# A change to a kernel

A Trainium2 kernel in Tile. Each change is traced through the code before it is run; then its result is given, and at the end why.

## The inputs

From the reference program:

~~~python
D_MODEL = 1024
BATCH = 1
SEQ = 512
DEPTH = 1
N_MEM = 256
XATTN_HEADS = 4
XATTN_HEAD_DIM = D_MODEL // XATTN_HEADS
D_FF = 2816
GLA_HEADS = 4
GLA_DK = 64
GLA_DV = 128
GLA_KEY_W = GLA_HEADS * GLA_DK
GLA_VAL_W = GLA_HEADS * GLA_DV
GATE_RANK = 16
GATE_TAU = 16.0
CHUNK = 64
CONV_W = 512
CONV_K = 3
D_MIX = GLA_VAL_W + CONV_W
EPS = 1e-6
IN_SPLITS = (GLA_KEY_W, GLA_KEY_W, GLA_VAL_W, GLA_VAL_W, GATE_RANK, GATE_RANK,
             CONV_W, CONV_W, CONV_W)
D_IN = sum(IN_SPLITS)
kernel_name = "hybrid_gla_shortconv_macaron_memxattn"
_drawn_inputs = setup_inputs
def setup_inputs(seed: int = 0) -> dict:
    key = jax.random.key(seed)
    ks = iter(jax.random.split(key, 40))
    def dense(shape, fan_in):
        return jax.random.normal(next(ks), shape, jnp.float32) * (fan_in ** -0.5)
    def gain(shape):
        return 1.0 + 0.02 * jax.random.normal(next(ks), shape, jnp.float32)
    def small(shape, scale=0.02, offset=0.0):
        return offset + scale * jax.random.normal(next(ks), shape, jnp.float32)
    L = DEPTH
    return {
        "x": jax.random.normal(next(ks), (BATCH, SEQ, D_MODEL), jnp.float32),
        "mem": jax.random.normal(next(ks), (BATCH, N_MEM, D_MODEL), jnp.float32),
        "ffn1_norm": gain((L, D_MODEL)),
        "ffn1_w_gate": dense((L, D_MODEL, D_FF), D_MODEL),
        "ffn1_w_up": dense((L, D_MODEL, D_FF), D_MODEL),
        "ffn1_w_down": dense((L, D_FF, D_MODEL), D_FF),
        "mix_norm": gain((L, D_MODEL)),
        "w_in": dense((L, D_MODEL, D_IN), D_MODEL),
        "gate_fwd_w": dense((L, GATE_RANK, GLA_KEY_W), GATE_RANK),
        "gate_fwd_b": small((L, GLA_KEY_W), 0.5, 1.0),
        "gate_bwd_w": dense((L, GATE_RANK, GLA_KEY_W), GATE_RANK),
        "gate_bwd_b": small((L, GLA_KEY_W), 0.5, 1.0),
        "gla_norm": gain((L, GLA_VAL_W)),
        "conv_w": dense((L, CONV_K, CONV_W), CONV_K),
        "conv_b": small((L, CONV_W)),
        "w_out": dense((L, D_MIX, D_MODEL), D_MIX),
        "xattn_norm": gain((L, D_MODEL)),
        "mem_norm": gain((L, D_MODEL)),
        "xattn_w_q": dense((L, D_MODEL, D_MODEL), D_MODEL),
        "xattn_w_kv": dense((L, D_MODEL, 2 * D_MODEL), D_MODEL),
        "xattn_w_o": dense((L, D_MODEL, D_MODEL), D_MODEL),
        "ffn2_norm": gain((L, D_MODEL)),
        "ffn2_w_gate": dense((L, D_MODEL, D_FF), D_MODEL),
        "ffn2_w_up": dense((L, D_MODEL, D_FF), D_MODEL),
        "ffn2_w_down": dense((L, D_FF, D_MODEL), D_FF),
        "final_norm": gain((D_MODEL,)),
    }
def setup_inputs(seed=0):
    import zlib
    import numpy as np
    out = dict(_drawn_inputs(seed))
    spreads = {}
    factors = {'ffn1_norm': 4.826,
     'gate_bwd_w': 2.696,
     'gla_norm': 8.0,
     'conv_b': 5.562,
     'xattn_norm': 8.0,
     'mem_norm': 8.0,
     'ffn2_norm': 8.0,
     'final_norm': 2.805}
    for name, (base, spread) in spreads.items():
        noise = np.random.default_rng([zlib.crc32(name.encode()), seed]).standard_normal(out[name].shape)
        drawn = base * np.exp(spread * noise) if base else spread * noise
        out[name] = __import__('jax').numpy.asarray(drawn.astype(out[name].dtype))
    for name, factor in factors.items():
        out[name] = (out[name] * factor).astype(out[name].dtype)
    return out
~~~

## The kernel

This version passes the check below.

~~~python
from contextlib import ExitStack
import concourse.bass as bass
import concourse.tile as tile
from concourse import mybir
from concourse.masks import make_identity
from concourse._compat import with_exitstack
F32 = mybir.dt.float32
F32R = mybir.dt.float32r
I32 = mybir.dt.int32
AF = mybir.ActivationFunctionType
ALU = mybir.AluOpType
AX = mybir.AxisListType
P = 128
T = 512
D = 1024
KD = D // P
DFF = 2816
KF = DFF // P
NM = 256
EPS = 1e-6
H = 4
NCH = 8
WARM = 10
AHEAD = 150
@with_exitstack
def layer_kernel(ctx: ExitStack, tc: tile.TileContext, t: dict, outT: bass.AP):
    nc = tc.nc
    const = ctx.enter_context(tc.tile_pool(name="const", bufs=1))
    resid = ctx.enter_context(tc.tile_pool(name="resid", bufs=1))
    wpool = ctx.enter_context(tc.tile_pool(name="wpool", bufs=2))
    act = ctx.enter_context(tc.tile_pool(name="act", bufs=1))
    tmp = ctx.enter_context(tc.tile_pool(name="tmp", bufs=2))
    small = ctx.enter_context(tc.tile_pool(name="small", bufs=2))
    psum = ctx.enter_context(tc.tile_pool(name="psum", bufs=8, space=bass.MemoryType.PSUM))
    def after(later, earlier):
        tc.add_manual_dep(later.ins, earlier.ins.name,
                          mybir.DependencyInfo(mybir.DependencyClass.NoSync, mybir.DependencyReason.DATA),
                          reason="order of the activation tables")
    def bank(name):
        return psum.tile([P, T], F32, tag="bank", name=name)
    def big(name, dt=F32):
        return act.tile([P, T], dt, tag="big", name=name, bufs=44)
    def unit(src, n, name):
        raw = wpool.tile([P, n], F32, tag="raw", name=f"raw_{name}", bufs=4)
        hi = wpool.tile([P, n], F32R, tag="whi", name=f"whi_{name}", bufs=3)
        lo = wpool.tile([P, n], F32R, tag="wlo", name=f"wlo_{name}", bufs=3)
        if src is not None:
            with tc.high_priority(AHEAD):
                nc.sync.dma_start(raw, src)
                wsplit(raw, hi, lo, slice(0, n))
            return hi, lo
        return raw, hi, lo
    def wsplit(raw, hi, lo, c):
        nc.scalar.activation(hi[:, c], raw[:, c], AF.Copy)
        nc.vector.tensor_tensor(lo[:, c], raw[:, c], hi[:, c].bitcast(F32), ALU.subtract)
    def mm3(ps, whi, wlo, xhi, xlo, start, stop):
        nc.tensor.matmul(ps, lhsT=whi, rhs=xhi, start=start, stop=False)
        nc.tensor.matmul(ps, lhsT=whi, rhs=xlo, start=False, stop=False)
        nc.tensor.matmul(ps, lhsT=wlo, rhs=xhi, start=False, stop=stop)
        tick()
    pend = []
    def tick():
        if pend:
            pend.pop(0)()
    def flush():
        while pend:
            pend.pop(0)()
    def mm_cols(ps, w, x, ks, first=True, last=True, tok=slice(0, T)):
        whi, wlo = w
        for n, (kw, kx) in enumerate(ks):
            c = slice(kw * P, (kw + 1) * P)
            mm3(ps, whi[:, c], wlo[:, c], x[kx][0][:, tok], x[kx][1][:, tok],
                first and n == 0, last and n == len(ks) - 1)
    ALL = [(k, k) for k in range(KD)]
    ones = const.tile([P, P], F32, name="ones")
    nc.gpsimd.memset(ones, 1.0)
    mhalf = const.tile([P, 4], F32, name="mhalf")
    nc.gpsimd.memset(mhalf, -0.5)
    first_table = small.tile([P, 4], F32, tag="warm", name="first_table", bufs=1)
    nc.scalar.activation(first_table, mhalf, AF.Silu)
    wps = bank("warm")
    for i in range(WARM):
        nc.tensor.matmul(wps[:, 0:P], lhsT=ones, rhs=ones, start=(i == 0), stop=(i == WARM - 1))
    onesr = const.tile([P, P], F32R, name="onesr")
    nc.scalar.activation(onesr, ones, AF.Copy)
    ident = const.tile([P, P], F32, name="ident")
    make_identity(nc, ident)
    gains = const.tile([P, 6, KD], F32, name="gains")
    headc = const.tile([P, 2 * H], F32, name="headc")
    convc = const.tile([P, 4, 4], F32, name="convc")
    G1, GMIX, GXA, GMEM, G2, GFIN = range(6)
    x = [resid.tile([P, T], F32, name=f"x{d}") for d in range(KD)]
    xs = [(resid.tile([P, T], F32R, name=f"xh{d}"), resid.tile([P, T], F32R, name=f"xl{d}"))
          for d in range(KD)]
    def split(src, hi, lo):
        nc.scalar.activation(hi, src, AF.Copy)
        nc.vector.tensor_tensor(lo, src, hi.bitcast(F32), ALU.subtract)
    def scaled_split(src, g, hi, lo):
        nc.scalar.activation(hi, src, AF.Copy, scale=g)
        nc.vector.scalar_tensor_tensor(lo, src, g, hi.bitcast(F32), ALU.mult, ALU.subtract)
    def rstd_tok(sq, n, width, name):
        ps = bank(f"rt_{name}")
        r = small.tile([P, n], F32, tag="rt", name=f"r_{name}", bufs=3)
        def one(i, m):
            nc.tensor.matmul(ps[:, i:i + 1], lhsT=sq[m][:, i * P:(i + 1) * P], rhs=ones[:, 0:1],
                             start=(i == 0 and m == 0), stop=(i == n - 1 and m == len(sq) - 1), skip_group_check=True)
        def rest():
            ms = small.tile([P, n], F32, tag="ms", name=f"ms_{name}")
            nc.vector.tensor_scalar(ms, ps[:, 0:n], 1.0 / width, EPS, ALU.mult, ALU.add)
            nc.gpsimd.tensor_tensor(r, ms, mhalf[:, 0:n], ALU.pow)
        todo = [[lambda i=i, m=m: one(i, m) for i in range(n)] for m in range(len(sq))]
        todo[-1].append(rest)
        return r, todo
    def spread(r, n, name, parts=2):
        flush()
        if parts == 1:
            ps = bank(f"sp_{name}")[:, 0:n * P]
            dg = tmp.tile([P, T], F32, tag="sq", name=f"dg_{name}", bufs=2)[:, 0:n * P]
            nc.vector.tensor_tensor(dg.rearrange("p (i c) -> p i c", c=P), ident.unsqueeze(1).broadcast_to([P, n, P]),
                                    r.unsqueeze(2).broadcast_to([P, n, P]), ALU.mult)
            nc.tensor.matmul(ps, lhsT=ones, rhs=dg, start=True, stop=True)
            return ps
        ps = bank(f"sp_{name}")[:, 0:n * P]
        rh = small.tile([P, n], F32R, tag="rh", name=f"rh_{name}")
        rl = small.tile([P, n], F32R, tag="rl", name=f"rl_{name}")
        nc.vector.tensor_copy(rh, r)
        nc.vector.tensor_tensor(rl, r, rh.bitcast(F32), ALU.subtract)
        for m, part in enumerate((rh, rl)):
            dg = tmp.tile([P, T], F32R, tag="sq", name=f"dg_{name}{m}", bufs=2)[:, 0:n * P]
            nc.vector.tensor_tensor(dg.rearrange("p (i c) -> p i c", c=P), ident.unsqueeze(1).broadcast_to([P, n, P]),
                                    part.bitcast(F32).unsqueeze(2).broadcast_to([P, n, P]), ALU.mult)
            nc.tensor.matmul(ps, lhsT=onesr, rhs=dg, start=(m == 0), stop=(m == 1))
        return ps
    class Norm:
        def __init__(self, gi, name):
            self.gi, self.name = gi, name
            self.ssq = tmp.tile([P, T], F32, tag="ssq", name=f"ssq_{name}", bufs=1)
        def scale(self, d):
            if self.gi != GFIN:
                scaled_split(x[d], gains[:, self.gi, d:d + 1], xs[d][0], xs[d][1])
        def square(self, d):
            if d == 0:
                nc.scalar.activation(self.ssq, x[d], AF.Square)
            else:
                sq = tmp.tile([P, T], F32, tag="sq", name=f"sq_{self.name}{d}", bufs=2)
                nc.scalar.activation(sq, x[d], AF.Square)
                nc.gpsimd.tensor_tensor(self.ssq, self.ssq, sq, ALU.add)
        def add(self, d):
            self.scale(d)
            self.square(d)
        def tok(self):
            self.r, todo = rstd_tok([self.ssq], 4, D, self.name)
            pend.extend(todo[0])
            return self.r
        def rows(self):
            ps = spread(self.r, 4, self.name)
            rstd = tmp.tile([P, T], F32, tag="rstd", name=f"rstd_{self.name}", bufs=1)
            nc.scalar.copy(rstd, ps)
            return rstd
    DOWN = ((0, 8), (8, 15), (15, KF))
    def first_units(wgu, norm):
        g, u = unit(None, D, "ga0"), unit(None, D, "ua0")
        for k in range(0, KD, 2):
            c = slice(k * P, (k + 2) * P)
            for d in (k, k + 1):
                nc.sync.dma_start(x[d], t["xT"][d * P:(d + 1) * P, :])
                if d == k:
                    nc.sync.dma_start(g[0][:, c], wgu[0, 0][:, c])
                else:
                    nc.sync.dma_start(u[0][:, c], wgu[0, 1][:, c])
        for k in range(0, KD, 2):
            c = slice(k * P, (k + 2) * P)
            norm.scale(k)
            wsplit(*g, c)
            wsplit(*u, c)
            norm.scale(k + 1)
        return g[1:], u[1:]
    def ffn(wgu, wd, norm, nxt, name, first=None):
        hs = []
        rstd = None
        def finish(f, pg, pu):
            a = tmp.tile([P, T], F32, tag="fa", name=f"fa_{name}{f}")
            nc.vector.tensor_tensor(a, pg, rstd, ALU.mult)
            s = tmp.tile([P, T], F32, tag="fs", name=f"fs_{name}{f}")
            nc.scalar.activation(s, a, AF.Silu)
            b = tmp.tile([P, T], F32, tag="fb", name=f"fb_{name}{f}")
            nc.vector.tensor_tensor(b, pu, rstd, ALU.mult)
            h = tmp.tile([P, T], F32, tag="fh", name=f"fh_{name}{f}")
            nc.gpsimd.tensor_tensor(h, s, b, ALU.mult)
            hh, hl = big(f"hh_{name}{f}", F32R), big(f"hl_{name}{f}", F32R)
            split(h, hh, hl)
            hs.append((hh, hl))
        waiting = []
        wait = 1 if first is None else 2
        for f in range(KF):
            pg, pu = bank(f"pg_{name}{f}"), bank(f"pu_{name}{f}")
            if f == 0 and first is not None:
                g, u = first
                for k in range(KD):
                    mm_cols(pg, g, xs, [(k, k)], k == 0, k == KD - 1)
                    mm_cols(pu, u, xs, [(k, k)], k == 0, k == KD - 1)
                for d in range(KD):
                    norm.square(d)
            else:
                if f == wait:
                    norm.tok()
                mm_cols(pg, unit(wgu[f, 0], D, f"g{name}{f}"), xs, ALL)
                flush()
                mm_cols(pu, unit(wgu[f, 1], D, f"u{name}{f}"), xs, ALL)
                if f == wait:
                    rstd = norm.rows()
            waiting.append((f, pg, pu))
            if rstd is not None:
                for w in waiting:
                    finish(*w)
                waiting = []
        for d in range(KD):
            us = [unit(wd[d, :, k0 * P:k1 * P], (k1 - k0) * P, f"d{name}{d}{k0}") for k0, k1 in DOWN]
            if nxt is None and d == KD - 1:
                finale(us, hs)
                return
            ps = bank(f"pd_{name}{d}")
            for u, (k0, k1) in zip(us, DOWN):
                mm_cols(ps, u, hs, [(k - k0, k) for k in range(k0, k1)], k0 == 0, k1 == KF)
            nc.vector.scalar_tensor_tensor(x[d], ps, 0.5, x[d], ALU.mult, ALU.add)
            (nxt or nf).add(d)
    def finale(us, hs):
        last = KD - 1
        half = T // 2
        toks = [slice(i * half, (i + 1) * half) for i in range(2)]
        sq = [tmp.tile([P, T], F32, tag="sq", name=f"sq_f{i}", bufs=2)[:, 0:half] for i in range(2)]
        parts = [rstd_tok([nf.ssq[:, tok], sq[i]], half // P, D, f"f{i}") for i, tok in enumerate(toks)]
        for i, tok in enumerate(toks):
            y = [tmp.tile([P, T], F32, tag=("fa", "fb", "fs", "fh")[d], name=f"y{d}_{i}") for d in range(KD // 2)]
            def gain(d, tok=tok, y=y):
                nc.scalar.activation(y[d // 2][:, (d % 2) * half:(d % 2 + 1) * half], x[d][:, tok], AF.Copy,
                                     scale=gains[:, GFIN, d:d + 1])
            def out(i=i, tok=tok, y=y):
                ps = spread(parts[i][0], half // P, f"f{i}", 1)
                for d in range(KD // 2):
                    nc.vector.tensor_tensor(y[d].rearrange("p (e c) -> p e c", c=half),
                                            y[d].rearrange("p (e c) -> p e c", c=half),
                                            ps.unsqueeze(1).broadcast_to([P, 2, half]), ALU.mult)
                    nc.sync.dma_start(outT[2 * d * P:2 * (d + 1) * P, tok].rearrange("(e p) c -> p e c", p=P),
                                      y[d].rearrange("p (e c) -> p e c", c=half))
            for d in range(last):
                gain(d)
            ps = bank(f"pd_f{i}")[:, 0:half]
            if i == 0:
                pend.extend([lambda: None] * 10 + parts[0][1][0] + parts[1][1][0])
            for u, (k0, k1) in zip(us, DOWN):
                mm_cols(ps, u, hs, [(k - k0, k) for k in range(k0, k1)], k0 == 0, k1 == KF, tok)
            nc.vector.scalar_tensor_tensor(x[last][:, tok], ps, 0.5, x[last][:, tok], ALU.mult, ALU.add)
            nc.vector.tensor_tensor(sq[i], x[last][:, tok], x[last][:, tok], ALU.mult)
            gain(last)
            if i == 0:
                pend.extend([lambda: None] * 3 + parts[0][1][1] + [lambda: None] * 7 + [out])
            else:
                flush()
                for f in parts[1][1][1]:
                    f()
                out()
    nc.scalar.dma_start(gains, t["gains"])
    n1 = Norm(G1, "n1")
    first = first_units(t["w1gu"], n1)
    nmix = Norm(GMIX, "nmix")
    ffn(t["w1gu"], t["w1d"], n1, nmix, "a", first)
    win = t["win"]
    NP = H // 2
    DIRS = range(2)
    nc.sync.dma_start(headc, t["headc"])
    nc.sync.dma_start(convc, t["convc"])
    gbias = const.tile([P, 2 * NP], F32, name="gbias")
    for r in DIRS:
        for hh in range(2):
            nc.sync.dma_start(gbias[hh * 64:(hh + 1) * 64, r * NP:(r + 1) * NP],
                              t["headc"][r * 64:(r + 1) * 64, hh:H:2])
    gatew = big("gatew")[0:32, :]
    for r in DIRS:
        nc.sync.dma_start(gatew[:, r * NP * P:(r + 1) * NP * P].rearrange("p (h c) -> p h c", c=64),
                          t["gatew"].rearrange("p (h r c) -> p r h c", r=2, c=64)[:, r])
    gh, gl = big("gh", F32R)[0:32, :], big("gl", F32R)[0:32, :]
    split(gatew, gh, gl)
    mraw = [big(f"mraw{i}") for i in range(KD // 2)]
    for i in range(KD // 2):
        nc.sync.dma_start(mraw[i], t["memT"][i])
    mf = const.tile([P, P], F32, name="mf")
    mb = const.tile([P, P], F32, name="mb")
    nc.gpsimd.memset(mf, 1.0)
    nc.gpsimd.memset(mb, 1.0)
    nc.gpsimd.affine_select(mf, mf, pattern=[[1, P]], compare_op=ALU.is_ge, fill=0.0, base=0, channel_multiplier=-1)
    nc.gpsimd.affine_select(mb, mb, pattern=[[-1, P]], compare_op=ALU.is_ge, fill=0.0, base=0, channel_multiplier=1)
    nc.gpsimd.memset(mf[0:64, 64:128], 0.0)
    nc.gpsimd.memset(mb[64:128, 0:64], 0.0)
    rst = [big(f"rst{r}") for r in DIRS]
    for r, first_of in enumerate((0, 63)):
        nc.gpsimd.memset(rst[r], 1.0)
        nc.gpsimd.memset(rst[r][:, first_of:T:64], 0.0)
    VK = {0: (256, 4), 1: (288, 3)}
    vps = {}
    def vz(part, at=None, then=None):
        width, per = VK[part]
        for i in range(4):
            if part == 0:
                if i % 2 == 0:
                    vb = bank(f"vps0{i}")
                vps[0, i] = vb[:, (i % 2) * width:(i % 2 + 1) * width]
            else:
                vps[1, i] = bank(f"vps1{i}")[:, 0:width]
        for j, src in enumerate(win[f"v{part}"]):
            n = min(per, KD - j * per)
            whi, wlo = unit(src[:, 0:n * width], n * width, f"wv{part}{j}")
            for kk in range(n):
                k = j * per + kk
                if k == at:
                    then()
                c = slice(kk * width, (kk + 1) * width)
                for i in range(4):
                    tk = slice(i * P, (i + 1) * P)
                    st = k == 0 and (part == 1 or i % 2 == 0)
                    for m, (xv, wv) in enumerate(((0, whi), (0, wlo), (1, whi))):
                        nc.tensor.matmul(vps[part, i], lhsT=xs[k][xv][:, tk], rhs=wv[:, c], start=st and m == 0,
                                         stop=(k == KD - 1 and m == 2), skip_group_check=True)
                    tick()
    vz(1, 4, nmix.tok)
    rtok = nmix.r
    v = [big(f"v{i}") for i in range(4)]
    zn = small.tile([P, 4, 32], F32, tag="zn", name="zn", bufs=1)
    flush()
    for i in range(4):
        nc.vector.tensor_scalar_mul(zn[:, i, :], vps[1, i][:, 256:288], rtok[:, i:i + 1])
    rstd = nmix.rows()
    for i in range(4):
        nc.vector.tensor_scalar_mul(v[i][:, 256:512], vps[1, i][:, 0:256], rtok[:, i:i + 1])
    q2 = [big(f"q2_{j}") for j in range(NP)]
    k2 = [big(f"k2_{j}") for j in range(NP)]
    def qk(dst, key, j, sc, between=None):
        ps = bank(f"{key}ps{j}")
        w = unit(win[key][j], D, f"w{key}{j}")
        mm_cols(ps, w, xs, ALL[:4], True, False)
        if between:
            between()
        mm_cols(ps, w, xs, ALL[4:], False, True)
        nc.vector.scalar_tensor_tensor(dst[j], ps, sc, rstd, ALU.mult, ALU.mult)
    zh = tmp.tile([32, T], F32R, tag="fa", name="zh")
    zl = tmp.tile([32, T], F32R, tag="fa", name="zl")
    def turn_z():
        zps = bank("zps")
        for i in range(4):
            nc.tensor.transpose(zps[0:32, i * P:(i + 1) * P], zn[:, i, :], ident)
        nc.scalar.copy(zh, zps[0:32, :])
        nc.vector.tensor_tensor(zl, zps[0:32, :], zh.bitcast(F32), ALU.subtract)
    GT = [(r, j) for j in range(NP) for r in DIRS]
    lgs, ts, lns = {}, {}, []
    def gates():
        for r, j in GT:
            ps = bank(f"gps{r}{j}")
            n = r * NP + j
            c = slice(n * P, (n + 1) * P)
            mm3(ps, gh[:, c], gl[:, c], zh, zl, True, True)
            ta = big(f"ta{r}{j}")
            nc.scalar.activation(ta, ps, AF.Abs, bias=gbias[:, n:n + 1])
            mn = big(f"mn{r}{j}")
            nc.vector.tensor_scalar(mn, ps, gbias[:, n:n + 1], 0.0, ALU.add, ALU.min)
            lgs[r, j] = mn
            ts[r, j] = ta
        exps = [nc.scalar.activation(ts[g], ts[g], AF.Exp, scale=-1.0) for g in GT]
        lns.extend(nc.scalar.activation(ts[g], ts[g], AF.Ln, bias=1.0) for g in GT)
        for ln in lns:
            for e in exps:
                after(ln, e)
        for g in GT:
            nc.vector.tensor_tensor(lgs[g], lgs[g], ts[g], ALU.subtract)
    qk(q2, "q", 0, 0.125, turn_z)
    qk(q2, "q", 1, 0.125, gates)
    qin, kin, kst, dec = {}, {}, {}, {}
    def gate(r, j):
        bc, lg = ts[r, j], lgs[r, j]
        if r == 0:
            nc.vector.tensor_tensor_scan(bc, rst[0], lg, 0.0, ALU.mult, ALU.add)
        else:
            nc.vector.tensor_tensor_scan(bc[:, ::-1], rst[1][:, ::-1], lg[:, ::-1], 0.0, ALU.mult, ALU.add)
        last_of = 63 if r == 0 else 0
        blh = small.tile([P, NCH], F32, tag="bl", name=f"bl{r}{j}", bufs=4)
        nc.vector.tensor_copy(blh, bc[:, last_of:T:64])
        nc.vector.tensor_tensor(lg.rearrange("p (n c) -> p n c", c=64), blh.unsqueeze(2).broadcast_to([P, NCH, 64]),
                                bc.rearrange("p (n c) -> p n c", c=64), ALU.subtract)
        dh = small.tile([P, NCH], F32, tag="dec", name=f"dec{r}{j}", bufs=4)
        e1 = big(f"e1{r}{j}")
        e = nc.scalar.activation(e1, bc, AF.Exp, scale=1.0 / 16.0)
        for ln in lns:
            after(e, ln)
        nc.scalar.activation(lg, lg, AF.Exp, scale=1.0 / 16.0)
        nc.scalar.activation(bc, bc, AF.Exp, scale=-1.0 / 16.0)
        nc.scalar.activation(dh, blh, AF.Exp, scale=1.0 / 16.0)
        dec[r, j] = dh
        nc.vector.tensor_tensor(lg, k2[j], lg, ALU.mult)
        kst[r, j] = lg
        nc.gpsimd.tensor_tensor(bc, k2[j], bc, ALU.mult)
        kin[r, j] = bc
        nc.gpsimd.tensor_tensor(e1, q2[j], e1, ALU.mult)
        qin[r, j] = e1
    qk(k2, "k", 0, 1.0)
    qk(k2, "k", 1, 1.0)
    gate(0, 0)
    vz(0)
    for i in range(4):
        nc.vector.tensor_scalar_mul(v[i][:, 0:256], vps[0, i], rtok[:, i:i + 1])
    gate(1, 0)
    ROWS = [slice(0, 64), slice(64, 128)]
    sr = []
    mixed = [None] * KD
    def gla(j):
        Ss = {}
        def S(r, rows, n):
            return Ss[r][n // 4][rows, (n % 4) * P:(n % 4 + 1) * P]
        for r in DIRS:
            tp = bank(f"tp{r}{j}")
            for i in range(4):
                nc.tensor.transpose(tp[:, i * P:(i + 1) * P], kst[r, j][:, i * P:(i + 1) * P], ident)
            kn = big(f"kn{r}{j}")
            nc.scalar.copy(kn, tp)
            Ss[r] = [big(f"S{r}{j}{i}") for i in range(2)]
            order = list(range(NCH)) if r == 0 else list(range(NCH))[::-1]
            nc.gpsimd.memset(S(r, slice(0, P), order[0]), 0.0)
            yield
            dS = [bank(f"dS{r}{j}{i}") for i in range(2)]
            for n in order:
                tk = ROWS[n % 2]
                for hh in range(2):
                    h = 2 * j + hh
                    nc.tensor.matmul(dS[n % 2][ROWS[hh], (n // 2) * P:(n // 2 + 1) * P],
                                     lhsT=kn[tk, (n // 2) * P + hh * 64:(n // 2) * P + (hh + 1) * 64],
                                     rhs=v[n // 2][tk, h * P:(h + 1) * P],
                                     start=n in order[:2], stop=n in order[-2:], skip_group_check=True)
            def ds(n):
                return dS[n % 2][:, (n // 2) * P:(n // 2 + 1) * P]
            full = slice(0, P)
            nc.vector.tensor_copy(S(r, full, order[1]), ds(order[0]))
            for a, b in zip(order[1:], order[2:]):
                nc.vector.scalar_tensor_tensor(S(r, full, b), S(r, full, a), dec[r, j][:, a:a + 1], ds(a),
                                               ALU.mult, ALU.add)
            yield
        aps = [[bank(f"ap{j}{hh}{r}") for r in DIRS] for hh in range(2)]
        for i in range(4):
            c = slice(i * P, (i + 1) * P)
            for r in DIRS:
                for hh in range(2):
                    nc.tensor.matmul(aps[hh][r][:, c], lhsT=kin[r, j][ROWS[hh], c], rhs=qin[r, j][ROWS[hh], c],
                                     start=(i == 0), stop=(i == 3), skip_group_check=True)
        atts = []
        for hh in range(2):
            att = big(f"att{j}{hh}")
            nc.gpsimd.memset(att, 0.0)
            def put(mask, src):
                nc.vector.copy_predicated(att.rearrange("p (i c) -> p i c", c=P),
                                          mask.bitcast(I32).unsqueeze(1).broadcast_to([P, 4, P]),
                                          src.rearrange("p (i c) -> p i c", c=P))
            put(mb, aps[hh][1])
            both = big(f"both{j}{hh}")
            nc.vector.tensor_tensor(both, aps[hh][0], att, ALU.add)
            put(mf, both)
            atts.append(att)
        yield
        ops = [bank(f"ops{j}{hh}") for hh in range(2)]
        for hh in range(2):
            h = 2 * j + hh
            for i in range(4):
                c = slice(i * P, (i + 1) * P)
                nc.tensor.matmul(ops[hh][:, c], lhsT=v[i][:, h * P:(h + 1) * P], rhs=atts[hh][:, c],
                                 start=(i == 0), stop=False, skip_group_check=True)
        for n in range(NCH):
            c = slice(n * 64, (n + 1) * 64)
            for r in DIRS:
                for hh in range(2):
                    nc.tensor.matmul(ops[hh][:, c], lhsT=S(r, ROWS[hh], n), rhs=qin[r, j][ROWS[hh], c],
                                     start=False, stop=(n == NCH - 1 and r == 1), skip_group_check=True)
        os, sqs = [], []
        for hh in range(2):
            sq = big(f"osq{j}{hh}")
            nc.scalar.activation(sq, ops[hh], AF.Square)
            o = big(f"o{j}{hh}")
            nc.vector.tensor_copy(o, ops[hh])
            os.append(o)
            sqs.append(sq)
        yield
        rs = []
        for hh in range(2):
            r_, todo = rstd_tok([sqs[hh]], 4, P, f"o{j}{hh}")
            pend.extend(todo[0])
            rs.append(r_)
        yield
        for hh in range(2):
            nc.gpsimd.tensor_tensor(os[hh], os[hh], sr[2 * j + hh], ALU.mult)
        for hh in range(2):
            h = 2 * j + hh
            ps = spread(rs[hh], 4, f"o{h}")
            nc.vector.scalar_tensor_tensor(os[hh], os[hh], headc[:, H + h:H + h + 1], ps, ALU.mult, ALU.mult)
            ah, al = big(f"ah{h}", F32R), big(f"al{h}", F32R)
            split(os[hh], ah, al)
            mixed[h] = (ah, al)
            yield
    rstd2 = big("rstd2")
    nc.vector.tensor_tensor(rstd2, rstd, rstd, ALU.mult)
    def conv(j):
        cps = bank(f"cps{j}")
        mm_cols(cps, unit(win["c"][j], D, f"wc{j}"), xs, ALL)
        cs = tmp.tile([P, T], F32, tag="fa", name=f"cs{j}")
        nc.vector.tensor_tensor(cs, cps, rstd2, ALU.mult)
        yield
        xps = bank(f"xps{j}")
        mm_cols(xps, unit(win["x"][j], D, f"wx{j}"), xs, ALL)
        u = tmp.tile([P, T], F32, tag="fh", name=f"u{j}")
        nc.vector.tensor_tensor(u, xps, cs, ALU.mult)
        cv = tmp.tile([P, T], F32, tag="fb", name=f"cv{j}")
        nc.scalar.activation(cv, u, AF.Identity, scale=convc[:, j, 1:2], bias=convc[:, j, 3:4])
        nc.vector.scalar_tensor_tensor(cv[:, 1:T], u[:, 0:T - 1], convc[:, j, 0:1], cv[:, 1:T], ALU.mult, ALU.add)
        nc.vector.scalar_tensor_tensor(cv[:, 0:T - 1], u[:, 1:T], convc[:, j, 2:3], cv[:, 0:T - 1], ALU.mult, ALU.add)
        nc.gpsimd.tensor_tensor(cv, cv, rstd, ALU.mult)
        yield
        bps = bank(f"bps{j}")
        mm_cols(bps, unit(win["b"][j], D, f"wb{j}"), xs, ALL)
        bs = tmp.tile([P, T], F32, tag="fs", name=f"bs{j}")
        nc.vector.tensor_tensor(bs, bps, cv, ALU.mult)
        ch, cl = big(f"ch{j}", F32R), big(f"cl{j}", F32R)
        split(bs, ch, cl)
        mixed[4 + j] = (ch, cl)
        yield
    mem = {}
    def mem_squares():
        mssq = big("mssq")
        nc.scalar.activation(mssq, mraw[0], AF.Square)
        for i in range(1, KD // 2):
            sq = tmp.tile([P, T], F32, tag="sq", name=f"msq{i}", bufs=2)
            nc.scalar.activation(sq, mraw[i], AF.Square)
            nc.vector.tensor_tensor(mssq, mssq, sq, ALU.add)
        r_, todo = rstd_tok([mssq[:, 0:NM], mssq[:, NM:2 * NM]], 2, D, "mem")
        for part in todo:
            pend.extend(part)
        mem["r"] = r_
    def mem_rows():
        mem["rows"] = big("mr")[:, 0:NM]
        nc.scalar.copy(mem["rows"], spread(mem["r"], 2, "mem"))
    ms = []
    def mem_split(d):
        raw = mraw[d // 2][:, (d % 2) * NM:(d % 2 + 1) * NM]
        f = tmp.tile([P, T], F32, tag="fa", name=f"mf{d}")[:, 0:NM]
        nc.vector.scalar_tensor_tensor(f, raw, gains[:, GMEM, d:d + 1], mem["rows"], ALU.mult, ALU.mult)
        m2 = big(f"mem{d}", F32R)
        split(f, m2[:, 0:NM], m2[:, NM:2 * NM])
        ms.append(m2)
    def evict_split(ps, hi, lo):
        nc.scalar.activation(hi, ps, AF.Copy)
        nc.vector.tensor_tensor(lo, ps, hi.bitcast(F32), ALU.subtract)
    mk = []
    def mem_keys():
        for n in range(KD):
            ps = bank(f"mkps{n}")
            whi, wlo = unit(t["wk"][n], D, f"wk{n}")
            for k in range(KD):
                c = slice(k * P, (k + 1) * P)
                mm3(ps[:, 0:NM], whi[:, c], wlo[:, c], ms[k][:, 0:NM], ms[k][:, NM:2 * NM], k == 0, k == KD - 1)
            m2 = big(f"mk{n}", F32R)
            evict_split(ps[:, 0:NM], m2[:, 0:NM], m2[:, NM:2 * NM])
            mk.append(m2)
            yield
    mv = []
    def mem_values():
        mvp = [[bank(f"mvp{i}{c}") for c in range(2)] for i in range(2)]
        for k in range(KD):
            whi, wlo = unit(t["wv"][k], D, f"wmv{k}")
            for i in range(2):
                for c in range(2):
                    cs = slice(c * T, (c + 1) * T)
                    mh, ml = ms[k][:, i * P:(i + 1) * P], ms[k][:, NM + i * P:NM + (i + 1) * P]
                    nc.tensor.matmul(mvp[i][c], lhsT=mh, rhs=whi[:, cs], start=(k == 0), stop=False)
                    nc.tensor.matmul(mvp[i][c], lhsT=mh, rhs=wlo[:, cs], start=False, stop=False)
                    nc.tensor.matmul(mvp[i][c], lhsT=ml, rhs=whi[:, cs], start=False, stop=(k == KD - 1))
                    tick()
            if k < KD - 1:
                yield
        for i in range(2):
            row = []
            for c in range(2):
                vh, vl = big(f"mvh{i}{c}", F32R), big(f"mvl{i}{c}", F32R)
                evict_split(mvp[i][c], vh, vl)
                row.append((vh, vl))
            mv.append(row)
        yield
    def silu_r():
        for h in range(H):
            rps = bank(f"rps{h}")
            mm_cols(rps, unit(win["r"][h], D, f"wr{h}"), xs, ALL)
            a = tmp.tile([P, T], F32, tag="fa", name=f"ra{h}")
            nc.vector.tensor_tensor(a, rps, rstd, ALU.mult)
            s = big(f"rs{h}")
            nc.scalar.activation(s, a, AF.Silu)
            sr.append(s)
            yield
    def chain(gens):
        for g in gens:
            yield from g
    g0, g1 = gla(0), gla(1)
    cv = chain(conv(j) for j in range(4))
    rr, kk = silu_r(), mem_keys()
    next(cv)
    next(g0)
    next(cv)
    next(g0)
    gate(0, 1)
    next(g0)
    next(cv)
    next(g0)
    gate(1, 1)
    next(cv)
    next(g0)
    mem_squares()
    next(cv)
    next(g0)
    mem_rows()
    next(cv)
    for h in range(H):
        next(rr)
        if h == 0:
            next(g1)
        if h == 1:
            next(g1)
            next(g1)
        if h == 2:
            next(g1)
        mem_split(2 * h)
        mem_split(2 * h + 1)
    next(g0)
    next(kk)
    next(g1)
    next(kk)
    next(g0)
    next(g0)
    next(kk)
    next(g1)
    next(cv)
    next(g1)
    next(cv)
    next(cv)
    next(g1)
    next(g1)
    for _ in cv:
        pass
    for _ in kk:
        pass
    for _ in mem_values():
        pass
    def project(w, src, order, nxt, name):
        for d in range(KD):
            ps = bank(f"pp_{name}{d}")
            mm_cols(ps, unit(w[d], D, f"{name}{d}"), src, order)
            nc.vector.tensor_tensor(x[d], ps, x[d], ALU.add)
            nxt.add(d)
    nxa = Norm(GXA, "nxa")
    project(t["wout"], mixed, [(i, (i + 4) % KD) for i in range(KD)], nxa, "wo")
    sc = small.tile([P, 4], F32, tag="sc", name="sc", bufs=1)
    qx = []
    def queries(n):
        ps = bank(f"qxps{n}")
        mm_cols(ps, unit(t["wq"][n], D, f"wq{n}"), xs, ALL)
        qh, ql = big(f"qxh{n}", F32R), big(f"qxl{n}", F32R)
        nc.scalar.activation(qh, ps, AF.Copy)
        nc.vector.tensor_tensor(ql, ps, qh.bitcast(F32), ALU.subtract)
        qx.append((qh, ql))
    p_t = {}
    def scores(h):
        pe2 = [big(f"pe{h}{i}") for i in range(2)]
        p_t[h] = [pe2[i // 2][:, (i % 2) * NM:(i % 2 + 1) * NM] for i in range(4)]
        for i in range(4):
            sp = bank(f"sp{h}{i}")
            tk = slice(i * P, (i + 1) * P)
            for j in range(2):
                n = 2 * h + j
                kh, kl = mk[n][:, 0:NM], mk[n][:, NM:2 * NM]
                nc.tensor.matmul(sp[:, 0:NM], lhsT=qx[n][0][:, tk], rhs=kh, start=(j == 0), stop=False)
                nc.tensor.matmul(sp[:, 0:NM], lhsT=qx[n][0][:, tk], rhs=kl, start=False, stop=False)
                nc.tensor.matmul(sp[:, 0:NM], lhsT=qx[n][1][:, tk], rhs=kh, start=False, stop=(j == 1))
            pe = p_t[h][i]
            mx = small.tile([P, 1], F32, tag="mx", name=f"mx{h}{i}", bufs=4)
            nc.vector.reduce_max(mx, sp[:, 0:NM], AX.X)
            nb = small.tile([P, 1], F32, tag="nb", name=f"nb{h}{i}", bufs=4)
            nc.vector.scalar_tensor_tensor(nb, mx, -1.0, sc[:, i:i + 1], ALU.mult, ALU.mult)
            sm = small.tile([P, 1], F32, tag="sm", name=f"sm{h}{i}", bufs=4)
            nc.scalar.activation(pe, sp[:, 0:NM], AF.Exp, scale=sc[:, i:i + 1], bias=nb, accum_out=sm)
            ri = small.tile([P, 1], F32, tag="ri", name=f"ri{h}{i}", bufs=4)
            nc.vector.reciprocal(ri, sm)
            nc.vector.tensor_scalar_mul(pe, pe, ri)
    pts = {}
    def turn(h):
        pts[h] = []
        for m in range(2):
            tp = bank(f"xtp{h}{m}")
            for i in range(4):
                nc.tensor.transpose(tp[:, i * P:(i + 1) * P], p_t[h][i][:, m * P:(m + 1) * P], ident)
            ph, pl = big(f"pth{h}{m}", F32R), big(f"ptl{h}{m}", F32R)
            nc.scalar.activation(ph, tp, AF.Copy)
            nc.vector.tensor_tensor(pl, tp, ph.bitcast(F32), ALU.subtract)
            pts[h].append((ph, pl))
    xo = []
    def values(h):
        for j in range(2):
            n = 2 * h + j
            op = bank(f"xop{n}")
            for m in range(2):
                cs = slice((n % 4) * P, (n % 4 + 1) * P)
                vh, vl = mv[m][n // 4]
                mm3(op, vh[:, cs], vl[:, cs], pts[h][m][0], pts[h][m][1], m == 0, m == 1)
            oh, ol = big(f"xoh{n}", F32R), big(f"xol{n}", F32R)
            nc.scalar.activation(oh, op, AF.Copy)
            nc.vector.tensor_tensor(ol, op, oh.bitcast(F32), ALU.subtract)
            xo.append((oh, ol))
    queries(0)
    rx = nxa.tok()
    queries(1)
    nc.vector.tensor_scalar_mul(sc, rx, 1.0 / 16.0)
    for h in range(1, H):
        queries(2 * h)
        scores(h - 1)
        queries(2 * h + 1)
        turn(h - 1)
        if h > 1:
            values(h - 2)
    scores(H - 1)
    values(H - 2)
    n2 = Norm(G2, "n2")
    early = 2
    wo = []
    for d in range(early):
        wo.append((bank(f"pp_wx{d}"), unit(t["wxo"][d], D, f"wx{d}")))
        mm_cols(wo[d][0], wo[d][1], xo, ALL[:6], True, False)
    turn(H - 1)
    wo.append((bank(f"pp_wx{early}"), unit(t["wxo"][early], D, f"wx{early}")))
    mm_cols(wo[early][0], wo[early][1], xo, ALL[:6], True, False)
    values(H - 1)
    for d in range(KD):
        if d < len(wo):
            ps = wo[d][0]
            mm_cols(ps, wo[d][1], xo, ALL[6:], False, True)
        else:
            ps = bank(f"pp_wx{d}")
            mm_cols(ps, unit(t["wxo"][d], D, f"wx{d}"), xo, ALL)
        nc.vector.tensor_tensor(x[d], ps, x[d], ALU.add)
        n2.add(d)
    nf = Norm(GFIN, "nf")
    ffn(t["w2gu"], t["w2d"], n2, None, "b")
def _cols(w):
    k, n = w.shape
    return w.reshape(k // P, P, n // P, P).transpose(2, 1, 0, 3).reshape(n // P, P, k)
def _rows(w, g):
    k, n = w.shape
    return w.reshape(k // (P * g), g, P, n).transpose(0, 2, 1, 3).reshape(k // (P * g), P, g * n)
def _layout(i):
    import numpy as np
    a = {}
    a["xT"] = i["x"][0].T
    a["memT"] = i["mem"][0].T.reshape(KD // 2, 2, P, NM).transpose(0, 2, 1, 3).reshape(KD // 2, P, 2 * NM)
    g = [i["ffn1_norm"][0], i["mix_norm"][0], i["xattn_norm"][0], i["mem_norm"][0], i["ffn2_norm"][0], i["final_norm"]]
    a["gains"] = np.stack(g).reshape(6, KD, P).transpose(2, 0, 1)
    for n, f in (("1", "ffn1"), ("2", "ffn2")):
        a[f"w{n}gu"] = np.stack([_cols(i[f"{f}_w_gate"][0]), _cols(i[f"{f}_w_up"][0])], axis=1)
        a[f"w{n}d"] = _cols(i[f"{f}_w_down"][0])
    w = i["w_in"][0]
    a["win_q"], a["win_k"] = _cols(w[:, 0:256]), _cols(w[:, 256:512])
    a["win_r"] = _cols(w[:, 1024:1536])
    a["win_v0"] = _rows(w[:, 512:768], 4)
    vz = np.zeros((D + P, 288), w.dtype)
    vz[:D] = w[:, np.r_[768:1024, 1536:1568]]
    a["win_v1"] = _rows(vz, 3)
    a["win_b"], a["win_c"], a["win_x"] = (_cols(w[:, s:s + 512]) for s in (1568, 2080, 2592))
    gw = np.zeros((32, H, 2, 64), w.dtype)
    gw[0:16, :, 0, :] = i["gate_fwd_w"][0].reshape(16, H, 64)
    gw[16:32, :, 1, :] = i["gate_bwd_w"][0].reshape(16, H, 64)
    a["gatew"] = gw.reshape(32, H * P)
    gb = np.concatenate([i["gate_fwd_b"][0].reshape(H, 64), i["gate_bwd_b"][0].reshape(H, 64)], axis=1)
    a["headc"] = np.concatenate([gb.T, i["gla_norm"][0].reshape(H, P).T], axis=1)
    cv = np.concatenate([i["conv_w"][0], i["conv_b"]], axis=0)
    a["convc"] = cv.reshape(4, 4, P).transpose(2, 1, 0)
    a["wout"] = _cols(i["w_out"][0][np.r_[512:1024, 0:512]])
    a["wq"], a["wxo"] = _cols(i["xattn_w_q"][0]), _cols(i["xattn_w_o"][0])
    a["wk"], a["wv"] = _cols(i["xattn_w_kv"][0][:, :D]), _rows(i["xattn_w_kv"][0][:, D:], 1)
    return {k: np.ascontiguousarray(v) for k, v in a.items()}
def kernel(**inputs):
    import numpy as np
    import concourse.bacc as bacc
    from concourse.bass_utils import run_bass_kernel_spmd
    arrays = _layout({k: np.asarray(v) for k, v in inputs.items()})
    nc = bacc.Bacc("TRN2", target_bir_lowering=False, num_devices=1)
    aps = {n: nc.dram_tensor(f"in_{n}", a.shape, mybir.dt.from_np(a.dtype), kind="ExternalInput").ap()
           for n, a in arrays.items()}
    aps["win"] = {n[4:]: aps[n] for n in arrays if n.startswith("win_")}
    out = nc.dram_tensor("out_T", (D, T), F32, kind="ExternalOutput").ap()
    with tile.TileContext(nc) as tc:
        layer_kernel(tc, aps, out)
    r = run_bass_kernel_spmd(nc, [{f"in_{n}": a for n, a in arrays.items()}], core_ids=[0])
    return np.ascontiguousarray(r.results[0]["out_T"].T)[None]
~~~

## The check

Each version is built for the chip and then run in the instruction-level simulator with its race detector on. The run must end, and the outputs must be finite and agree with the reference within bounds. A version can fail by a data race, a semaphore race, a deadlock, NaN or inf, wrong values, a read of memory that it has not written, or a refusal by the build. The simulator fills memory that was never written with NaN and refuses most reads of bytes that still belong to an earlier tile. Tile gives a tile its slot at its first write; tiles of one tag take their slots in the order in which the code first writes them, while other ready work may be reordered; a deadlock over slots is found when the kernel is built.

## Change 1, to the kernel above

~~~diff
--- before.py
+++ after.py
@@ -74,8 +74,9 @@
     ALL = [(k, k) for k in range(KD)]
     ones = const.tile([P, P], F32, name="ones")
     nc.gpsimd.memset(ones, 1.0)
-    mhalf = const.tile([P, 4], F32, name="mhalf")
-    nc.gpsimd.memset(mhalf, -0.5)
+    mhalf8 = const.tile([P, 8], F32, name="mhalf")
+    nc.gpsimd.memset(mhalf8, -0.5)
+    mhalf = mhalf8[:, 0:4]
     first_table = small.tile([P, 4], F32, tag="warm", name="first_table", bufs=1)
     nc.scalar.activation(first_table, mhalf, AF.Silu)
     wps = bank("warm")
@@ -290,8 +291,11 @@
     nc.gpsimd.memset(mb, 1.0)
     nc.gpsimd.affine_select(mf, mf, pattern=[[1, P]], compare_op=ALU.is_ge, fill=0.0, base=0, channel_multiplier=-1)
     nc.gpsimd.affine_select(mb, mb, pattern=[[-1, P]], compare_op=ALU.is_ge, fill=0.0, base=0, channel_multiplier=1)
-    nc.gpsimd.memset(mf[0:64, 64:128], 0.0)
-    nc.gpsimd.memset(mb[64:128, 0:64], 0.0)
+    mdiag = const.tile([P, 2, 64], F32, name="mdiag")
+    for r, mask in enumerate((mf, mb)):
+        for p in range(2):
+            blk = slice(p * 64, (p + 1) * 64)
+            nc.vector.tensor_copy(mdiag[blk, r, :], mask[blk, blk])
     rst = [big(f"rst{r}") for r in DIRS]
     for r, first_of in enumerate((0, 63)):
         nc.gpsimd.memset(rst[r], 1.0)
@@ -441,65 +445,105 @@
                 nc.vector.scalar_tensor_tensor(S(r, full, b), S(r, full, a), dec[r, j][:, a:a + 1], ds(a),
                                                ALU.mult, ALU.add)
             yield
-        aps = [[bank(f"ap{j}{hh}{r}") for r in DIRS] for hh in range(2)]
+        aps = [bank(f"ap{j}{hh}") for hh in range(2)]
+        both = []
+        for hh in range(2):
+            bt = big(f"both{j}{hh}")
+            nc.gpsimd.memset(bt, 0.0)
+            both.append(bt)
+        HALF = T // 2
+        for r in DIRS:
+            for i in range(4):
+                for p in range(2):
+                    c = slice(i * P + p * 64, i * P + (p + 1) * 64)
+                    for hh in range(2):
+                        nc.tensor.matmul(aps[hh][ROWS[p], r * HALF + i * 64:r * HALF + (i + 1) * 64],
+                                         lhsT=kin[r, j][ROWS[hh], c], rhs=qin[r, j][ROWS[hh], c],
+                                         start=(r == 0 and i == 0), stop=(r == 1 and i == 3), skip_group_check=True)
+        att = big(f"att{j}")
+        for hh in range(2):
+            nc.vector.copy_predicated(both[hh].rearrange("p (r i c) -> p r i c", r=2, c=64),
+                                      mdiag.bitcast(I32).unsqueeze(2).broadcast_to([P, 2, 4, 64]),
+                                      aps[hh].rearrange("p (r i c) -> p r i c", r=2, c=64))
+            nc.vector.tensor_tensor(att[:, hh * HALF:(hh + 1) * HALF], both[hh][:, 0:HALF], both[hh][:, HALF:T],
+                                    ALU.add)
+        yield
+        ops = [bank(f"ops{j}{p}") for p in range(2)]
+        def oc(hh, i):
+            return slice(hh * HALF + i * 64, hh * HALF + (i + 1) * 64)
         for i in range(4):
-            c = slice(i * P, (i + 1) * P)
-            for r in DIRS:
-                for hh in range(2):
-                    nc.tensor.matmul(aps[hh][r][:, c], lhsT=kin[r, j][ROWS[hh], c], rhs=qin[r, j][ROWS[hh], c],
-                                     start=(i == 0), stop=(i == 3), skip_group_check=True)
-        atts = []
-        for hh in range(2):
-            att = big(f"att{j}{hh}")
-            nc.gpsimd.memset(att, 0.0)
-            def put(mask, src):
-                nc.vector.copy_predicated(att.rearrange("p (i c) -> p i c", c=P),
-                                          mask.bitcast(I32).unsqueeze(1).broadcast_to([P, 4, P]),
-                                          src.rearrange("p (i c) -> p i c", c=P))
-            put(mb, aps[hh][1])
-            both = big(f"both{j}{hh}")
-            nc.vector.tensor_tensor(both, aps[hh][0], att, ALU.add)
-            put(mf, both)
-            atts.append(att)
-        yield
-        ops = [bank(f"ops{j}{hh}") for hh in range(2)]
-        for hh in range(2):
-            h = 2 * j + hh
+            for hh in range(2):
+                h = 2 * j + hh
+                for p in range(2):
+                    nc.tensor.matmul(ops[p][:, oc(hh, i)], lhsT=v[i][ROWS[p], h * P:(h + 1) * P],
+                                     rhs=att[ROWS[p], oc(hh, i)], start=(i == 0 and hh == 0), stop=False,
+                                     skip_group_check=True)
+        last = []
+        for same in (True, False):
+            now = []
             for i in range(4):
-                c = slice(i * P, (i + 1) * P)
-                nc.tensor.matmul(ops[hh][:, c], lhsT=v[i][:, h * P:(h + 1) * P], rhs=atts[hh][:, c],
-                                 start=(i == 0), stop=False, skip_group_check=True)
-        for n in range(NCH):
-            c = slice(n * 64, (n + 1) * 64)
-            for r in DIRS:
-                for hh in range(2):
-                    nc.tensor.matmul(ops[hh][:, c], lhsT=S(r, ROWS[hh], n), rhs=qin[r, j][ROWS[hh], c],
-                                     start=False, stop=(n == NCH - 1 and r == 1), skip_group_check=True)
+                for r in DIRS:
+                    for hh in range(2):
+                        p = hh if same else 1 - hh
+                        n = 2 * i + p
+                        now.append(nc.tensor.matmul(ops[p][:, oc(hh, i)], lhsT=S(r, ROWS[hh], n),
+                                                    rhs=qin[r, j][ROWS[hh], n * 64:(n + 1) * 64], start=False,
+                                                    stop=(not same and i == 3 and r == 1), skip_group_check=True))
+            for m in now[:2]:
+                for e in last:
+                    tc.add_manual_dep(m.ins, e.ins.name,
+                                      mybir.DependencyInfo(mybir.DependencyClass.Sync, mybir.DependencyReason.DATA),
+                                      reason="the other row tile of this bank")
+            last = now[-2:]
         os, sqs = [], []
         for hh in range(2):
-            sq = big(f"osq{j}{hh}")
-            nc.scalar.activation(sq, ops[hh], AF.Square)
-            o = big(f"o{j}{hh}")
-            nc.vector.tensor_copy(o, ops[hh])
+            sq, o = big(f"osq{j}{hh}"), big(f"o{j}{hh}")
+            for p in range(2):
+                def tok_(t_):
+                    return t_.rearrange("p (i q c) -> p i q c", q=2, c=64)[:, :, p, :]
+                src = ops[p][:, hh * HALF:(hh + 1) * HALF].rearrange("p (i c) -> p i c", c=64)
+                nc.scalar.activation(tok_(sq), src, AF.Square)
+                nc.vector.tensor_tensor(tok_(o), src, tok_(sr[2 * j + hh]), ALU.mult)
             os.append(o)
             sqs.append(sq)
         yield
-        rs = []
+        rps = bank(f"rt_o{j}")
+        r8 = small.tile([P, 8], F32, tag="rt", name=f"r_o{j}", bufs=3)
+        def sums(hh, i):
+            nc.tensor.matmul(rps[:, hh * 4 + i:hh * 4 + i + 1], lhsT=sqs[hh][:, i * P:(i + 1) * P],
+                             rhs=ones[:, 0:1], start=(hh == 0 and i == 0), stop=(hh == 1 and i == 3),
+                             skip_group_check=True)
+        def roots():
+            ms = small.tile([P, 8], F32, tag="ms", name=f"ms_o{j}")
+            nc.vector.tensor_scalar(ms, rps[:, 0:8], 1.0 / P, EPS, ALU.mult, ALU.add)
+            nc.gpsimd.tensor_tensor(r8, ms, mhalf8, ALU.pow)
+        pend.extend([lambda hh=hh, i=i: sums(hh, i) for hh in range(2) for i in range(4)] + [roots])
+        yield
+        flush()
+        rh = small.tile([P, 8], F32R, tag="rh", name=f"rh_o{j}")
+        rl = small.tile([P, 8], F32R, tag="rl", name=f"rl_o{j}")
+        nc.vector.tensor_copy(rh, r8)
+        nc.vector.tensor_tensor(rl, r8, rh.bitcast(F32), ALU.subtract)
+        dgs = []
         for hh in range(2):
-            r_, todo = rstd_tok([sqs[hh]], 4, P, f"o{j}{hh}")
-            pend.extend(todo[0])
-            rs.append(r_)
+            for m, part in enumerate((rh, rl)):
+                dg = big(f"dg_o{j}{hh}{m}", F32R)
+                nc.vector.tensor_tensor(dg.rearrange("p (i c) -> p i c", c=P),
+                                        ident.unsqueeze(1).broadcast_to([P, 4, P]),
+                                        part[:, hh * 4:hh * 4 + 4].bitcast(F32).unsqueeze(2).broadcast_to([P, 4, P]),
+                                        ALU.mult)
+                dgs.append(dg)
         yield
         for hh in range(2):
-            nc.gpsimd.tensor_tensor(os[hh], os[hh], sr[2 * j + hh], ALU.mult)
-        for hh in range(2):
             h = 2 * j + hh
-            ps = spread(rs[hh], 4, f"o{h}")
+            ps = bank(f"sp_o{h}")
+            for m in range(2):
+                nc.tensor.matmul(ps, lhsT=onesr, rhs=dgs[2 * hh + m], start=(m == 0), stop=(m == 1))
             nc.vector.scalar_tensor_tensor(os[hh], os[hh], headc[:, H + h:H + h + 1], ps, ALU.mult, ALU.mult)
             ah, al = big(f"ah{h}", F32R), big(f"al{h}", F32R)
             split(os[hh], ah, al)
             mixed[h] = (ah, al)
-            yield
+        yield
     rstd2 = big("rstd2")
     nc.vector.tensor_tensor(rstd2, rstd, rstd, ALU.mult)
     def conv(j):
@@ -612,37 +656,42 @@
     next(cv)
     next(g0)
     gate(1, 1)
-    next(cv)
+    next(rr)
     next(g0)
+    next(rr)
     mem_squares()
     next(cv)
     next(g0)
+    next(cv)
     mem_rows()
+    next(g0)
+    next(g1)
     next(cv)
-    for h in range(H):
-        next(rr)
-        if h == 0:
-            next(g1)
-        if h == 1:
-            next(g1)
-            next(g1)
-        if h == 2:
-            next(g1)
-        mem_split(2 * h)
-        mem_split(2 * h + 1)
+    mem_split(0)
+    mem_split(1)
     next(g0)
-    next(kk)
     next(g1)
-    next(kk)
+    next(rr)
+    mem_split(2)
+    mem_split(3)
     next(g0)
-    next(g0)
-    next(kk)
+    next(g1)
+    next(g1)
+    next(rr)
+    mem_split(4)
+    mem_split(5)
     next(g1)
     next(cv)
     next(g1)
     next(cv)
-    next(cv)
+    mem_split(6)
+    mem_split(7)
     next(g1)
+    for _ in range(3):
+        next(kk)
+    next(g1)
+    next(kk)
+    next(kk)
     next(g1)
     for _ in cv:
         pass
~~~

### Trace

1. The hunks in order.
- H1: `mhalf8` [P,8] is memset, and `mhalf` becomes a view of columns 0:4.
- H2: the two off-block memsets of `mf` and `mb` go. `mdiag` [P,2,64] is filled by four DVE copies.
- H3a: the scores use two banks `aps[hh]` with 64x64 matmuls. `both` and a single `att` take tag "big".
- H3b: `ops[p]` is now per chunk parity, with `oc`, a two-pass state loop and manual Sync edges.
- H3c: eviction goes through `tok_`, and the read of `sr[2*j+hh]` moves two stages earlier.
- H3d: new `rps`, `r8` (tag rt), `ms`, `rh`/`rl` at [P,8], and four `dg` tiles in "big". The yields change.
- H4: the schedule of `next` calls is new.

2. H1 and H2. The memset covers all 8 columns, and `roots` reads [P,8]. Blocks 0:64 and 64:128 are written for both r, so all of `mdiag` is written. Input and output of each copy start on the same partition. Only diagonal blocks of the masks are now read, so the removed memsets covered bytes with no reader. `mf` keeps col>=row and `mb` keeps row>=col. Both include the diagonal, as the old `put(mb)`, add, `put(mf)` sequence did.

3. Yield count. `gla` yields twice for each r (4), then after att (5), eviction (6), pend (7), dgs (8) and the final stage (9).
- g0: four calls before `gate(1,1)`, then five in H4, 9 in all.
- g1: 1+1+2+1+1+1+1+1 = 9.
- rr: 4 calls for 4 yields. kk: 5 calls, then drained. cv: 8 of 12, then drained.
No StopIteration can occur, and `mixed[0..3]` is set.

4. Does `sr` exist when it is read? g0's sixth call comes after two `next(rr)`, so `sr[0]` and `sr[1]` exist. g1's sixth call comes after the fourth `next(rr)`. `mem_rows` follows `mem_squares` and `spread` flushes. `mem_split(7)` precedes the first `next(kk)`, so `ms[0..7]` is complete.

5. Accumulation flags in `aps[hh]`. `start` is true for r=0, i=0, and both p.
- p=0 writes partitions 0:64 (quadrants 0 and 1); p=1 writes 64:128 (quadrants 2 and 3).
- The Trainium skill, "PSUM — Partial Sum Buffer", says a first matmul clears the bits of the bank on the written quadrants only, so the two starts are independent.
- Columns: r=0, i=0 gives 0:64; r=0, i=3 gives 192:256; r=1, i=0 gives 256:320; r=1, i=3 gives 448:512. Each is written once onto clear bits, so the bank is fully written.
- The row tile is `ROWS[hh]` and the bank is `aps[hh]`, so each bank has one row tile.

6. Score values. The output is [key token of chunk 2i+p on partitions ROWS[p], query token]. The mask view [P,2,4,64] matches `(r i c)`. `both` is zeroed by the GpSimd memset, in SBUF, before the predicated copy. `att[:, hh*256+i*64+c]` is forward plus backward. `copy_predicated` has one PSUM input, and its SBUF operands start at partition 0.

7. `ops[p]`, first loop. `v[i][ROWS[p]]` holds the tokens of chunk 2i+p, and `att[ROWS[p], oc]` holds the matching keys. M=128, so `start` at i=0, hh=0 clears all four quadrants of each bank. The eight `oc` ranges tile 0:512 and are each overwritten once. Row tile p writes bank p.

8. State loop: can two row tiles write one bank together?
- With `same=True`, p=hh, so row tile hh writes bank hh, the same tile as in step 7.
- With `same=False`, row tile hh writes bank 1-hh.
- `last` = (i=3, r=1, hh=0 into bank 0) and (hh=1 into bank 1). `now[:2]` = (hh=0 into bank 1) and (hh=1 into bank 0).
- Each of these two gets a Sync edge on both of `last`. Tile keeps same-bank matmuls in queue order, so `last` holds each bank's final earlier writer, and the later second-pass writers of a bank follow the guarded one.
- The Trainium skill, "TensorE: Matmul & The Clock Gate", says matmuls start and end in program order, so waiting on the last one covers the earlier ones.
- The edges point backwards in trace order and form no cycle. The Sync class itself is new to this kernel, and the Trainium skill does not say how the builder treats it.

9. State coverage. Head 0 gets n=2i in pass one (bank 0) and n=2i+1 in pass two (bank 1). Head 1 gets the reverse. Every (hh, n, r) occurs once, in bank n%2 at columns `oc(hh, n//2)`, adding onto set bits. `stop` falls on the last matmul of each bank.

10. Eviction. `tok_` maps token i*128+p*64+c, which matches chunk 2i+p. Both p together fill `sq` and `o`. `sq` is the square of the raw output, and `o` already carries `sr`. The GpSimd multiply by `sr` is removed, so the factor is applied once. ACT and DVE reading one bank are serialized by Tile's bank tracking.

11. Norm. `sums` writes columns 0..7 with one `start` and K=128. `roots` writes `r8` before `flush()` returns in stage 8. `dgs[2*hh+m]` takes columns hh*4:hh*4+4, and `ps` sums the hi and lo parts. Tag "rt" has 3 slots. `rtok` has its last read at the `vps[0,i]` scaling, so `r_mem`, `r_o0` and `r_o1` fit. "rh"/"rl" tiles are read straight after their writes. Growth is 512 B for `mdiag`.

12. PSUM slots (8). Held across yields of `gla` is only `rps`, which is first written in the ticks of the next matmul group. Across the `gla` stages at most about three banks are pinned at once.

13. Tag "big" (44 slots): does a first write wait on a later instruction?
- Entering g0 stage 5: mraw 4, v 4, rstd2 1, ch/cl0 2, qin/kin pair 0: 4, S0 4, pair 1 qin/kin/kst 6, sr 1 = 26. `both` and `att` make 29.
- g0 stage 6: add sr1, mssq, osq/o 4, and drop `both`, giving about 32.
- Stage 8 of g0: mraw 4, v 4, rstd2, ch 4, pair 1: 5, S1 1, kn 1, sr0/sr1 freed, mr, mem 2, o 2, dg 4, giving about 29.
- g1 stage 6: mraw 1, v 4, rstd2, ch/cl 4, qin 2, S1 4, att, sr 2, mr, mem 6, ah/al 4, osq/o 4 = 34.
- g1 stage 9: rstd2, ch 4, mem 8, mk 5, ah/al 4+4, o 2, dg 4 = 32.
- End: ch 8, ah/al 8, mem 8, mk 8, mv 8 = 40, as in the passing version.
All points are below 44. The tmp tags "fa", "fb" and "fh" have 2 slots. `cs1` is held across `ra0` and `ra1`, which use the second slot in turn. `cs2` is held across mf0 to mf5, ra2 and ra3, each released by its own reader. `cv2` is read in the next `next(cv)`. None of these forms a cycle.

14. Weighing. No index, flag, coverage or slot fault was found. The riskiest new access is the second-pass write of row tile 1-p into `ops[p]`. It is closed by `tc.add_manual_dep(m.ins, e.ins.name, ...Sync...)` on `last`. A refusal of the 4-D `copy_predicated` operands or of the Sync edge is possible but is not shown by any printed line. The version is forecast to pass.

Verdict before the run: it passes the check (chance of passing: 77 in 100).

### Result

The version failed with a data race.

~~~text
PsumBankConflict: PSUM bank conflict (core 0): PE WRITE(ops01_3460) and the earlier PE WRITE(ops01_3460) both use PSUM bank 4, partitions 0-31, and nothing orders them: the earlier instruction is PE instruction #2162 and engine PE is only synchronized with PE instructions through #2102. PSUM collision: two Tensor Engine matmuls from different row tiles (stationary operands at SBUF partitions 64 and 0, tiling mode 64x128) write the same PSUM bank quadrant (partitions 0-127 and 0-127) without ordering. The PE array runs different row tiles of one tiling mode concurrently; on trn2 this is NRT error 1004 (PSUM_COLLISION) at 4 or more fp32 columns per matmul and silently wrong sums at 1-2 columns.
Prior Instruction I-3492 :  PE Matmult out=[dt.float32@ops01_3460_set+448:[[512, 128], [1, 64]]] in=[dt.float32@e110_3079_set+33216:[[512, 64], [1, 64]], dt.float32@S101_3216_set+33152:[[512, 64], [1, 128]]] start_tensor_calc=False stop_tensor_calc=False tile_size=(64, 128) tile_position=(64, 0) 
Current Instruction I-3493 :  PE Matmult out=[dt.float32@ops01_3460_set:[[512, 128], [1, 64]]] in=[dt.float32@e100_2952_set+64:[[512, 64], [1, 64]], dt.float32@S000_3129_set+128:[[512, 64], [1, 128]]] start_tensor_calc=False stop_tensor_calc=False tile_size=(64, 128) tile_position=(0, 0) 
~~~

## Trying a fix

The message names two matmuls into `ops01`, the `ops[1]` of `gla(0)`. The earlier writes +448, `oc(1, 3)`, from row tile 64 with `e110` and `S101`: pass one, i=3, r=1, hh=1. The current one writes column 0, `oc(0, 0)`, from row tile 0 with `e100` and `S000`: pass two, i=0, r=0, hh=0. These are `last[1]` and `now[0]`, exactly a pair given a Sync edge, yet PE is synchronized only through #2102, short of #2162. So the `tc.add_manual_dep` lines produced no completion wait, and queue order does not separate row tiles. `ops[0]` has the mirrored crossing. A repair that keeps both row tiles in one bank must supply a wait on completion or an explicit drain. A DVE read of both banks between passes gives PE to DVE to PE dependencies and keeps the two-bank layout, with no added bank or partial-sum addition.

~~~diff
--- before.py
+++ after.py
@@ -479,7 +479,6 @@
                                      rhs=att[ROWS[p], oc(hh, i)], start=(i == 0 and hh == 0), stop=False,
                                      skip_group_check=True)
-        last = []
+        turn_ps = small.tile([P, 2, 8], F32, tag="turnps", name=f"turnps{j}", bufs=1)
         for same in (True, False):
-            now = []
             for i in range(4):
                 for r in DIRS:
@@ -487,13 +486,10 @@
                         p = hh if same else 1 - hh
                         n = 2 * i + p
-                        now.append(nc.tensor.matmul(ops[p][:, oc(hh, i)], lhsT=S(r, ROWS[hh], n),
-                                                    rhs=qin[r, j][ROWS[hh], n * 64:(n + 1) * 64], start=False,
-                                                    stop=(not same and i == 3 and r == 1), skip_group_check=True))
-            for m in now[:2]:
-                for e in last:
-                    tc.add_manual_dep(m.ins, e.ins.name,
-                                      mybir.DependencyInfo(mybir.DependencyClass.Sync, mybir.DependencyReason.DATA),
-                                      reason="the other row tile of this bank")
-            last = now[-2:]
+                        nc.tensor.matmul(ops[p][:, oc(hh, i)], lhsT=S(r, ROWS[hh], n),
+                                         rhs=qin[r, j][ROWS[hh], n * 64:(n + 1) * 64], start=False,
+                                         stop=(i == 3 and r == 1), skip_group_check=True)
+            if same:
+                for p in range(2):
+                    nc.vector.tensor_copy(turn_ps[:, p, :], ops[p][:, 0:T:64])
         os, sqs = [], []
         for hh in range(2):
~~~

Each copy reads one column of all eight 64-column blocks, so it waits for every pass-one writer of its bank, and every pass-two writer waits for that read. The bits stay set, so sums continue. New risks are a mid-accumulation read, 64 bytes per partition for a tile nobody reads, as with `first_table`, and a value or race fault that the first one hid. Passing is likelier than not. Chance of passing: 85 in 100.

The patched version passed the check.

The run confirms that the DVE reads give the completion wait that the edges did not, and that the sums agree in the simulator (the patched version was not run on a chip). The patch cures the fault and keeps the two-bank layout. In each bank the second pass now starts only after the first has completed and been read, which is the wait that the edges were meant to give. The other place to mend is `ops` itself: a PSUM tile per row tile, with partial sums added at eviction.

## Why change 1 failed

The deciding rule is in the Trainium skill, "PSUM — Partial Sum Buffer": different row tiles may not write one PSUM bank at once, and software must synchronize them. Before the change each `ops[hh]` took its 64-row state writes from `ROWS[hh]` alone, so no two row tiles of that mode met in a bank. The fault is not the simulator's alone: by the message, colliding writes of 4 or more fp32 columns, such as these of 64, raise error 1004 on trn2 (not run on a chip).

The trace in hindsight. Step 8 found the right pair and closed it wrongly: "Each of these two gets a Sync edge on both of `last`", then "matmuls start and end in program order, so waiting on the last one covers the earlier ones". It assumed that the edge becomes a completion wait between two PE instructions, while admitting that the Sync class "is new to this kernel". Tile gives two TensorE instructions queue order only, and ending in order does not stop overlap. The code showed the handover from one row tile to the other in each bank with no access by another engine between the passes, which is what the patched version adds. Step 14's "It is closed by" was therefore unsupported. Step 13 also has harmless errors. At g0 stage 8 it still counts 4 `mraw` tiles, although `mem_split(0)` and `mem_split(1)` had already read the first. Its account of tag "fa" is false: both `next(rr)` calls that write `ra0` and `ra1` come before the `next(cv)` that writes `cs1`, and `cs2` is written only after `mf5` and `ra3`, so neither is held across them.

To carry over. When a change lets matmuls from different row tiles of one tiling mode write one PSUM bank quadrant, check that a wait or an explicit drain holds the later row tile's writes until the earlier one's are complete, or give each row tile a separate PSUM tile. In Tile, another engine's access to that bank between the two gives such a wait, as the patched version shows; queue order alone does not. A manual PE-to-PE dependency edge did not give a completion wait here.
